# A change to a kernel

A Trainium2 kernel in raw Bass. Each change is traced through the code before it is run; then its result is given, and at the end why.

## The inputs

From the reference program:

~~~python
D_MODEL = 1024
BATCH = 1
SEQ = 256
DEPTH = 2
GRID_W = 64
CTX_LEN = 256
HEAD_DIM = 64
A_HEADS = 4
A_VDIM = 2 * HEAD_DIM
A_WIDTH = A_HEADS * A_VDIM
B_HEADS = 8
B_KV_HEADS = 2
B_REP = B_HEADS // B_KV_HEADS
B_WIDTH = B_HEADS * HEAD_DIM
A_Q_COLS = A_HEADS * 2 * HEAD_DIM
A_K_COLS = A_HEADS * 2 * HEAD_DIM
A_V_COLS = A_WIDTH
B_Q_COLS = B_HEADS * HEAD_DIM
B_K_COLS = B_KV_HEADS * HEAD_DIM
B_V_COLS = B_KV_HEADS * HEAD_DIM
IN_COLS = A_Q_COLS + A_K_COLS + A_V_COLS + B_Q_COLS + B_K_COLS + B_V_COLS
IN_SPLITS = (A_Q_COLS,
             A_Q_COLS + A_K_COLS,
             A_Q_COLS + A_K_COLS + A_V_COLS,
             A_Q_COLS + A_K_COLS + A_V_COLS + B_Q_COLS,
             A_Q_COLS + A_K_COLS + A_V_COLS + B_Q_COLS + B_K_COLS)
MIX_WIDTH = A_WIDTH + B_WIDTH
CONV_WIDTH = 3
MLP_HIDDEN = 4 * D_MODEL
ROPE_THETA = 10000.0
ROPE_FREQS = HEAD_DIM // 4
Q_BLOCK = 128
N_EVEN = (DEPTH + 1) // 2
N_ODD = DEPTH // 2
N_MOD = 6
EPS = 1e-6
DEPTH_2 = 1
def setup_inputs(seed=0):
    out = dict(first_inputs(seed))
    for name, value in second_inputs(seed + 1).items():
        if name != "x":
            out[name + "_2"] = value
    return out
def setup_inputs(seed=0):
    import zlib
    import numpy as np
    out = dict(_drawn_inputs(seed))
    spreads = {}
    factors = {'diff_lambda': 8.0,
     'diff_subln_g': 8.0,
     'q_norm_g': 8.0,
     'k_norm_g': 8.0,
     'conv_b': 8.0,
     'moba_q_gain_2': 5.832,
     'moba_k_gain_2': 4.59,
     'ffn_norm_g_2': 8.0,
     'peer_w_q_2': 3.982,
     'peer_sub_keys_2': 3.956,
     'peer_u_2': 4.364,
     'peer_v_2': 3.966}
    for name, (base, spread) in spreads.items():
        noise = np.random.default_rng([zlib.crc32(name.encode()), seed]).standard_normal(out[name].shape)
        drawn = base * np.exp(spread * noise) if base else spread * noise
        out[name] = __import__('jax').numpy.asarray(drawn.astype(out[name].dtype))
    for name, factor in factors.items():
        out[name] = (out[name] * factor).astype(out[name].dtype)
    return out
~~~

## The kernel

This version passes the check below. Parts that the changes do not touch are left out, as marked.

~~~python
from contextlib import ExitStack, contextmanager
import numpy as np
import concourse.bass as bass
from concourse import mybir
F32 = mybir.dt.float32
F32R = mybir.dt.float32r
U32 = mybir.dt.uint32
ALU = mybir.AluOpType
ACT = mybir.ActivationFunctionType
AX_X = mybir.AxisListType.X
P = 128
T = 256
D = 1024
KC = D // P
RING = 4
TRIP = 8
UNIT = 1024
# ... lines 18 to 50 left out
FIRST_UNIT = {}
N_UNITS = 0
for _name, _n in STAGES:
    FIRST_UNIT[_name] = N_UNITS
    N_UNITS += _n
LATE_UNIT = [FIRST_UNIT[f"ada_mid{_n}"] + _k for _n in range(N_PROJ) for _k in range(len(late_after(_n)))]
# ... lines 57 to 60 left out
IS_SPLIT = [_name in SPLIT_STAGES for _name, _n in STAGES for _ in range(_n)]
SPLIT_NO = np.cumsum(IS_SPLIT).tolist()
# ... lines 63 to 77 left out
DEC = 384
SH1, SC1, G1, SH2, SC2, G2 = range(0, 48, 8)
LATE_ROW_ORDER = [*range(12), 14, 15, 16, 17, 12, 13, 18, 19]
# ... lines 81 to 87 stand in the diff
def groups_before(k):
    return range(-(-4 * k // 5), min(GROUPS, -(-4 * (k + 1) // 5)))
def tokens_gated(k):
# ... lines 91 to 96 left out
class Count:
    def __init__(self):
        self.n, self.i, self.per = 0, None, 0
    def add(self, k=1):
        self.n += k
        return self.now()
    def now(self):
        return self.n if self.i is None else self.i * self.per + self.n
# ... lines 105 to 115 left out
def build(nc, stream, x_t, x_rows, ctx_t, params, consts, decay, lam_in, rel_bias, onehot, dist_mask, ada_rows, ln_rows,
          bias_rows, out):
    with ExitStack() as ctx:
# ... lines 119 to 127 left out
        ring = sb("ring", [P, RING, UNIT])
        ring_hi = sb("ring_hi", [P, RING, UNIT], F32R)
        arena = sb("arena", [P, N_EXP * T])
        late = sb("late", [P, 4096])
        resid = sb("resid", [P, 2, D])
# ... lines 133 to 138 left out
        small = sb("small", [P, 160])
# ... lines 140 to 144 left out
        h_lo = rounded("h_lo", "h", [P, KC, T])
# ... lines 146 to 150 left out
        def param(name, k=0, n=1):
            a = PARAM[name] + k
            return par[:, a:a + n]
        def const(name, n=P):
            return cst[:, CONST[name]:CONST[name] + n]
# ... lines 156 to 164 left out
        ln_at = [area(21504, 2, D), area(27648, 2, D)]
        xn = area(23552, 2, D)
# ... lines 167 to 176 left out
        h_hi_1 = arena_r[:, 10752:12800].rearrange("p (a b) -> p a b", a=KC)
        h_hi_2 = arena_r[:, 19456:21504].rearrange("p (a b) -> p a b", a=KC)
# ... lines 179 to 215 left out
        bias = late[:, 0:2048].rearrange("p (h k) -> p h k", h=8)
# ... lines 217 to 231 left out
        nmax, sums, inv = small[:, 0:32], small[:, 32:64], small[:, 64:96]
        lam2, nlam, gsub = small[:, 96:98], small[:, 98:99], small[:, 99:100]
        mqg = small[:, 100:101]
        sc1p = small[:, 104:120].rearrange("p (k c) -> p k c", c=2)
# ... lines 236 to 247 stand in the diff
        landed = [sem(f"landed{s}") for s in range(RING)]
        hi_ready = sem("hi_ready")
        lo_ready = [sem(f"lo_ready{s}") for s in range(RING)]
        units_begun = sem("units_begun")
        full = [sem(f"full{b}") for b in range(8)]
        emptied = [sem(f"emptied{b}") for b in range(8)]
# ... lines 254 to 261 left out
        h_dve = sem("h_dve")
        h_act = sem("h_act")
# ... lines 264 to 267 left out
        stat_ready = sem("stat_ready")
        dev_ready = sem("dev_ready")
        scale_ready = sem("scale_ready")
        affine = sem("affine")
        x_ready = sem("x_ready")
        x_squared = sem("x_squared")
        pool_step = sem("pool_step")
        resid_done = sem("resid_done")
# ... lines 276 to 307 left out
        mark = {}
        def at_trip(i, per, value):
            return value if i is None else i * per + value
        def unit_hi(act, u, i=None):
            s = u % RING
            act.wait_ge(landed[s], at_trip(i, 16 * TRIP // RING, 16 * (u // RING + 1)))
            act.activation(ring_hi[:, s, :], ring[:, s, :], ACT.Copy).then_inc(hi_ready, 1)
        def unit_lo(eng, u, i=None):
            s = u % RING
            eng.wait_ge(hi_ready, at_trip(i, TRIP, SPLIT_NO[u]))
            eng.tensor_tensor(ring_lo[:, s, :], ring[:, s, :], ring_hi[:, s, :],
                              ALU.subtract).then_inc(lo_ready[s], 1)
        block = ctx.enter_context(nc.Block())
        @block.tensor
        def _(pe):
            fills = [Count() for _ in range(8)]
            n_squared = Count()
            def start_fill(b):
                if fills[b].i is not None:
                    assert fills[b].n > 0
                if fills[b].n:
                    pe.wait_ge(emptied[b], fills[b].now())
# ... lines 330 to 333 left out
            def split_unit(u, i=None):
                pe.wait_ge(hi_ready, at_trip(i, TRIP, SPLIT_NO[u]))
                return ring_hi[:, u % RING, :], ring_lo[:, u % RING, :]
            def wait_unit_lo(u, i=None):
                pe.wait_ge(lo_ready[u % RING], at_trip(i, TRIP // RING, SPLIT_IN_SLOT[u]))
            def k_tile(u, rhs, bank, i=None, at=0, done=True):
# ... lines 340 to 348 left out
                if done:
                    m.then_inc(full[bank], 1)
                    fills[bank].add()
            def h_tile(u, h_hi, bank, i=None):
                w_hi, w_lo = split_unit(u, i)
                start_fill(bank)
                for w, x in ((w_hi, h_hi), (w_hi, h_lo), (w_lo, h_hi)):
                    if w is w_lo:
                        wait_unit_lo(u, i)
                    for kc in range(KC):
                        begin = w is w_hi and x is h_hi and kc == 0
                        m = pe.matmul(ps[:, bank, 0:T], w[:, kc * P:(kc + 1) * P], x[:, kc, :], start=begin,
                                      stop=w is w_lo and kc == KC - 1)
                        if begin:
                            m.then_inc(units_begun, 1)
                m.then_inc(full[bank], 1)
                fills[bank].add()
# ... lines 366 to 389 stand in the diff
                for n in range(2):
                    w_hi, _ = split_unit(u + n)
                    for kc in range(KC):
                        m = pe.matmul(ps[:, 4 + n, 0:T], w_hi[:, kc * P:(kc + 1) * P], h_lo[:, kc, :], start=False,
# ... lines 394 to 398 left out
            def rows_product(w, x, tt, halves=(0, 1), start=False, stop=False, begin=False):
                for half in halves:
                    b = 2 * tt + half
                    m = pe.matmul(ps[:, b, :], x[:, tt * P:(tt + 1) * P], w[:, half * 512:(half + 1) * 512], start=start,
                                  stop=stop, skip_group_check=True)
                    if begin and half == halves[0]:
                        m.then_inc(units_begun, 1)
                    if stop:
                        m.then_inc(full[b], 1)
            def rows_unit(u, x_hi, x_lo, wait_hi, wait_lo, i=None, first=False):
                w_hi, w_lo = split_unit(u, i)
# ... lines 410 to 413 left out
                rows_product(w_hi, x_lo, 1)
                rows_product(w_hi, x_lo, 0)
                wait_unit_lo(u, i)
                rows_product(w_lo, x_hi, 0)
                rows_product(w_lo, x_hi, 1)
            def rows_group(u, x_his, x_los, waits_hi, waits_lo):
# ... lines 420 to 463 stand in the diff
                pe.matmul(shape, lhs, rhs, start=True, stop=True).then_inc(full[bank], 1)
                fills[bank].add()
            def bias_row():
# ... lines 467 to 481 left out
            def early_columns(g):
                pe.wait_ge(emptied[EARLY_BANKS[g]], fills[EARLY_BANKS[g]].now())
# ... lines 484 to 515 left out
            def late_unit(k, columns=True):
# ... lines 517 to 520 left out
                w_hi, w_lo = split_unit(LATE_UNIT[k])
# ... lines 522 to 779 left out
            h_tiles("conv_in", 8, h_hi_1)
            with rolled(pe, 2, [(fills[4], 4), (fills[5], 4)]) as i:
                for n in range(8, 16):
                    h_tile(FIRST_UNIT["conv_in"] + n, h_hi_1, 4 + n % 2, i)
# ... lines 784 to 788 left out
            h_tiles("in2_qk", 16, h_hi_2)
# ... lines 790 to 884 left out
            h_tiles("peer_q", 16, h_hi_3)
# ... lines 886 to 952 left out
        def _(act):
# ... lines 954 to 1027 left out
            def exp_a(m):
                for i in range(2):
                    c = 2 * (m % 2) + i
                    act.activation(ps[:, c, :], ps[:, c, :], ACT.Exp, bias=nmax[:, c:c + 1], scale=SCALE,
                                   accum_out=sums[:, c:c + 1]).then_inc(exp_ready, 1)
            def exp_b(m):
                c = m % 4
                act.activation(ps[:, c, :], ps[:, c, :], ACT.Exp, bias=nmax[:, c:c + 1], scale=SCALE,
                               accum_out=sums[:, c:c + 1]).then_inc(exp_ready, 1)
# ... lines 1037 to 1040 left out
            for m in range(MAPS + 2):
# ... lines 1042 to 1053 left out
                if m == A_MAPS:
                    act.wait_ge(row_out, 16)
                    toeplitz = bass.AP(bias_rows.tensor, bias_rows.offset, [[1, P], [DIST, 8], [1, T]])
                    act.dma_start(bias, toeplitz).then_inc(bias_in, 16)
                    act.dma_start(resid[:, :, :], x_rows.rearrange("t p d -> p t d")).then_inc(x_rows_in, 16)
                    act.wait_ge(h_dve, 2)
                    act.wait_ge(h_act, 2)
# ... lines 1061 to 1064 left out
                if m == HEADS_AT - 2:
                    act.wait_ge(o_ready, 1)
                    act.activation(sq[:, 0:4, :], o_a, ACT.Square).then_inc(squared, 1)
                if m == HEADS_AT:
                    roots(8)
# ... lines 1070 to 1079 stand in the diff
                act.activation(xn[:, tt, half * 512:(half + 1) * 512], ps[:, b, :], ACT.Identity,
                               scale=row_scale[:, tt:tt + 1], **kw).then_inc(emptied[b], 1)
            def to_features(dst, src, kc, scale, bias_):
                kw = {} if bias_ is None else {"bias": bias_[:, kc:kc + 1]}
# ... lines 1084 to 1105 stand in the diff
                    deviation(0)
                    if r:
                        act.wait_ge(resid_done, r)
# ... lines 1109 to 1141 stand in the diff
                def hidden(j):
                    b = 4 + j % 2
                    act.wait_ge(full[b], drains[b].add())
                    act.activation(hid[:, j % 4, :], ps[:, b, 0:T], ACT.Relu).then_inc(emptied[b], 1)
                    act.wait_ge(emptied[b], drains[b].now())
                    act.activation(hid2[:, j % 4, :], hid[:, j % 4, :], ACT.Square).then_inc(hid_ready, 1)
# ... lines 1148 to 1162 left out
            def split_and_drain(stage, n, dst, func=ACT.Copy, i=None, ahead=True):
                if ahead:
                    unit_hi(act, FIRST_UNIT[stage] + n + 2, i)
                drain(4 + n % 2, dst, func)
# ... lines 1167 to 1213 left out
            def exp_m(m):
# ... lines 1215 to 1217 left out
                act.activation(ps[:, b, 0:nk], ps[:, b, 0:nk], ACT.Exp, bias=nmax[:, c:c + 1],
                               accum_out=sums[:, c:c + 1]).then_inc(exp_ready, 1)
# ... lines 1220 to 1276 left out
        def _(dve):
            steps = Count()
            reads = {b: Count() for b in (0, 1, 2, 3, 6, 7)}
            def step(ins):
                ins.then_inc(dve_step, 1)
                steps.add()
            def settle():
                dve.wait_ge(dve_step, steps.now())
            def filled(b):
                dve.wait_ge(full[b], reads[b].add())
# ... lines 1287 to 1531 left out
            for m in range(MAPS + 3):
# ... lines 1533 to 1548 left out
                if m >= 4 and m % 2 == 0:
# ... lines 1550 to 1554 left out
                    if hd == 3:
                        dve.wait_ge(emptied[6], reads[6].n)
# ... lines 1557 to 1562 left out
            def wait_branch(name):
                dve.wait_ge(emptied[4], mark[name][0])
                dve.wait_ge(emptied[5], mark[name][1])
            def fold(ln, md, sc, sh):
# ... lines 1567 to 1569 left out
                step(dve.tensor_tensor(gs, g, exps, ALU.mult))
                step(dve.tensor_tensor(bs, b, exps, ALU.mult))
                settle()
                step(dve.tensor_tensor(bs, bs, mod[md][:, sh:sh + 8, 0], ALU.add))
# ... lines 1574 to 1596 stand in the diff
                        dve.wait_ge(scale_ready, n_scale.add())
                    else:
                        step(m)
                        settle()
# ... lines 1601 to 1640 stand in the diff
                to_h(scale, bias_, h_hi)
            def layer_norm(gate):
# ... lines 1643 to 1669 stand in the diff
                    dve.wait_ge(hid_ready, n_hid.add())
                    dve.tensor_copy(hid_hi[:, j % 4, :], hid2[:, j % 4, :]).then_inc(hid_hi_ready, 1)
                    dve.wait_ge(hid_hi_ready, n_hid.now())
                    dve.tensor_tensor(hid_lo[:, j % 4, :], hid2[:, j % 4, :], hid_hi[:, j % 4, :],
                                      ALU.subtract).then_inc(hid_lo_ready, 1)
                for j in range(3):
                    unit_lo(dve, u0 + 2 + j)
                    hidden(j)
                with rolled(dve, 7, [(n_hid, 4)]) as i:
                    for j in range(3, 7):
                        hidden(j)
# ... lines 1681 to 1686 stand in the diff
            split_hidden(FIRST_UNIT["mlp0"])
            fold(1, 1, SC1, SH1)
            dve.wait_ge(resid_done, 1)
# ... lines 1690 to 1695 left out
            for kc in range(KC):
                if kc == 0:
                    unit_lo(dve, FIRST_UNIT["conv_in"] + 2)
                b, fill = conv_bank(3 * kc)
                dve.wait_ge(emptied[b], fill)
                b, fill = conv_bank(3 * kc + 1)
                dve.wait_ge(full[b], fill)
# ... lines 1703 to 1710 stand in the diff
                for tap in (1, 2):
                    settle()
# ... lines 1713 to 1727 stand in the diff
            split_hidden(FIRST_UNIT["mlp1"])
            dve.wait_ge(resid_done, 3)
            dve.wait_ge(ln_rows_in[3], 32)
            def block1_x(tt, half):
                b = 2 * tt + half
                c = slice(half * 512, (half + 1) * 512)
                step(dve.scalar_tensor_tensor(out=ps[:, b, :], in0=ps[:, b, :], scalar=mean_var[:, tt, 0:1],
                                              in1=ln_at[1][:, 0, c], op0=ALU.subtract, op1=ALU.mult))
                settle()
                dve.scalar_tensor_tensor(out=ps[:, b, :], in0=ps[:, b, :], scalar=row_scale[:, tt:tt + 1],
                                         in1=ln_at[1][:, 1, c], op0=ALU.mult, op1=ALU.add).then_inc(x_ready, 1)
                dve.wait_ge(x_ready, n_x.add())
            gate = g_rows[1][:, 1, :]
# ... lines 1741 to 1751 stand in the diff
                    filled(tt)
                    dve.tensor_copy(dst, ps[:, tt, :]).then_inc(emptied[tt], 1)
            flat_z = zz.rearrange("p a b -> p (a b)")
            def norm_mqk(f, inverse):
                dst = flat_z[:, 2048 + 512 * f:2048 + 512 * (f + 1)]
# ... lines 1757 to 1776 left out
            dve.wait_ge(emptied[7], reads[7].n)
# ... lines 1778 to 1821 left out
            dve.wait_ge(emptied[7], reads[7].n)
# ... lines 1823 to 1831 left out
            for n in range(KC):
                b, fill = branch_bank("moba_out", n)
                dve.wait_ge(full[b], fill)
                if n == 0:
                    for q in (4, 5):
                        dve.wait_ge(emptied[q], mark["ret_out"][q - 4])
                src = ps[:, b, 0:T]
# ... lines 1839 to 1842 left out
                split_tile(src, merged_hi[:, n, :], merged_lo[:, n, :])
                dve.sem_inc(emptied[b], 1)
            def block2_x(tt, half):
                b = 2 * tt + half
# ... lines 1847 to 1852 stand in the diff
                    for g4 in range(2):
                        b = 2 * tt + g4
                        filled(b)
# ... lines 1856 to 1858 left out
            for b in range(4):
                dve.wait_ge(emptied[b], reads[b].n)
# ... lines 1861 to 1977 left out
            for tt in range(2):
                for half in range(2):
                    b = 2 * tt + half
                    dve.wait_ge(full[b], mark["experts"][b])
# ... lines 1982 to 1984 left out
        def _(pool):
            def units_lo(stage, trips, which=range(TRIP)):
                with pool.Fori(0, trips) as i:
                    for n in which:
                        unit_lo(pool, FIRST_UNIT[stage] + n, i)
            odd = range(1, TRIP, 2)
            for k in range(LATE_ADA):
                if k < MID_ADA or k % 4 != 3 or k == LATE_ADA - 1:
                    unit_lo(pool, LATE_UNIT[k])
            n_pool = Count()
            def residual(r):
                after = mark["rows", r]
# ... lines 1997 to 2036 stand in the diff
        def _(sp):
            def load(v, s):
                sp.dma_start(ring[:, s, :], stream[v]).then_inc(landed[s], 16)
            for s in range(RING):
                load(s, s)
            with sp.Fori(1, N_UNITS // RING) as r:
                for s in range(RING):
                    sp.wait_ge(units_begun, r * RING + (s + 2 - RING))
                    load(r * RING + s, s)
            for v in range(N_UNITS // RING * RING, N_UNITS):
                sp.wait_ge(units_begun, v + 2 - RING)
                load(v, v % RING)
            for tt in range(2):
                sp.wait_ge(dve_rows, 2 * tt + 1)
                sp.dma_start(out[tt, :, 0:512], resid[:, tt, 0:512]).then_inc(stored, 16)
# ... lines 2052 to 2079 left out
    half = HEAD // 2
# ... lines 2081 to 2100 left out
def _units(a):
# ... lines 2102 to 2105 left out
    def mlp(w1, w2):
# ... lines 2107 to 2109 left out
    def rows(w):
# ... lines 2111 to 2157 left out
    def features(v):
        return np.ascontiguousarray(v.reshape(T, KC, P).transpose(2, 1, 0))
# ... lines 2160 to 2176 left out
~~~

## The check

Each version is built for the chip and then run in the instruction-level simulator with its race detector on. The run must end, and the outputs must be finite and agree with the reference within bounds. A version can fail by a data race, a semaphore race, a deadlock, NaN or inf, wrong values, a read of memory that it has not written, or a refusal by the build. The simulator fills memory that was never written with NaN and refuses most reads of bytes that still belong to an earlier tile. The race detector takes semaphore waits and drains, with what follows from them, as order. Queue order serves between TensorE's matmuls and transposes, except in the row-tile case below; on another engine it does not order a compute instruction's write after an earlier compute instruction's read, whatever the distance. It also counts as data races, when nothing orders them, two engines on one PSUM bank and 32-partition quadrant, reads included; two matmuls from different row tiles of one tiling mode into one bank and quadrant; and two Pool instructions in which different Q7 cores both read or both write the same 16 partitions, the cores being counted from each operand's start partition. A wait on an engine's compute instruction covers its earlier compute instructions. Most reads of SBUF or PSUM bytes last written under another tensor's name are refused, padding included.

## Change 1, to the kernel above

~~~diff
--- before.py
+++ after.py
@@ -81,7 +81,10 @@
 LATE_ROWS = [divmod(EARLY_ADA + 4 * _r, ADA_UNITS) for _r in LATE_ROW_ORDER]
 MIX_ORDER = (4, 5, 0, 1, 6, 2, 3, 7)
 MIX_TILES_AT = {4: 1, 5: 2, 0: 3, 1: 3, 6: 4, 2: 5, 3: 5, 7: 6}
-FIRST_ORDER = (0, 1, 2, 4, 3, 5, 6, 7)
+TURN_ORDER = (0, 1, 4, 5, 2, 3, 6, 7)
+FIRST_ORDER = (0, 4, 1, 5, 2, 6, 3, 7)
+TURN_BANKS = (6, 7, 0, 1)
+ACT_TILES = 6
 GROUP = 4
 def is_gate_row(at):
     return at // 8 * 8 in (G1, G2)
@@ -236,12 +239,16 @@
         gs, bs = small[:, 120:128], small[:, 128:136]
         mean_var = small[:, 136:140].rearrange("p (t a) -> p t a", t=2)
         row_scale, row_shift = small[:, 140:142], small[:, 142:144]
-        row_sums, eps_col = small[:, 144:146], small[:, 146:147]
+        row_sums, eps_col = small[:, 144:148].rearrange("p (t a) -> p t a", t=2), small[:, 148:149]
+        root_shift = small[:, 149:151]
         exps = small[:, 152:160]
         ps = ctx.enter_context(nc.psum_tensor("ps", [P, 8, 512], F32))
+        turn_ps = [ps[:, TURN_BANKS[kc // 2], kc % 2 * T:(kc % 2 + 1) * T] for kc in range(KC)]
         iota_ps = ps[:, 3, 0:P]
         bn = ps[:, 4, 384:408].rearrange("p (t a b) -> p t a b", t=2, a=2)
-        dev_ps, root_ps = ps[:, 5, 408:410], ps[:, 4, 410:412]
+        mean_ps = ps[:, 4, 412:416].rearrange("p (t a) -> p t a", t=2)
+        dev_ps = [ps[:, 5, 408:409], ps[:, 5, 409:410]]
+        root_ps = [ps[:, 7, 0:1], ps[:, 4, 410:411]]
         hot = ps[:, 0:4, :].rearrange("p b (n a) -> p (b n) a", a=TOPK)
         pick_u = ps[:, 7, P:2 * P].bitcast(U32)
         iota16_ps = ps[:, 7, 0:TOPK]
@@ -366,24 +373,20 @@
             n_norm = Count()
             def first_tiles(u, h_hi):
                 r = n_norm.n - 1
-                for n in range(2):
-                    w_hi, w_lo = split_unit(u + n)
-                    b = 4 + n
-                    start_fill(b)
-                    for w in (w_hi, w_lo):
-                        if w is w_lo:
+                for part in range(2):
+                    for n in range(2):
+                        w = split_unit(u + n)[part]
+                        b = 4 + n
+                        if part == 0:
+                            start_fill(b)
+                        else:
                             wait_unit_lo(u + n)
                         for kc in FIRST_ORDER:
-                            if n == 0 and w is w_hi:
-                                if kc == 0:
-                                    pe.wait_ge(h_act, 2 + 5 * r + 1)
-                                if kc < 4:
-                                    pe.wait_ge(h_dve, 2 + 5 * r + 2 + kc)
-                                else:
-                                    pe.wait_ge(h_act, 2 + 5 * r + 2 + kc - 4)
+                            if n == 0 and part == 0:
+                                pe.wait_ge(h_dve if kc < 4 else h_act, 2 + 4 * r + kc % 4 + 1)
                             m = pe.matmul(ps[:, b, 0:T], w[:, kc * P:(kc + 1) * P], h_hi[:, kc, :],
-                                          start=w is w_hi and kc == 0, stop=False)
-                            if n == 0 and w is w_hi and kc == 0:
+                                          start=part == 0 and kc == 0, stop=False)
+                            if n == 0 and part == 0 and kc == 0:
                                 m.then_inc(units_begun, 1)
                 for b in (0, 6, 7, 1):
                     pe.wait_ge(emptied[b], fills[b].now())
@@ -420,44 +423,39 @@
                 for k in range(GROUP):
                     w_hi, w_lo = split_unit(u + k)
                     waits_hi[k]()
-                    for halves in (((0, 1),) if k < GROUP - 1 else ((0,), (1,))):
-                        rows_product(w_hi, x_his[k], 0, halves, begin=k == 0)
-                        if halves[0] == 0:
-                            waits_lo[k]()
-                        rows_product(w_hi, x_los[k], 0, halves)
-                        if halves[0] == 0:
-                            wait_unit_lo(u + k)
-                        rows_product(w_lo, x_his[k], 0, halves, stop=k == GROUP - 1)
-                pieces = [(0, (0, 1)), (1, (0, 1)), (2, (0,)), (3, (0,)), (2, (1,)), (3, (1,))]
+                    rows_product(w_hi, x_his[k], 0, begin=k == 0)
+                    waits_lo[k]()
+                    rows_product(w_hi, x_los[k], 0)
+                    wait_unit_lo(u + k)
+                    rows_product(w_lo, x_his[k], 0, stop=k == GROUP - 1)
+                pieces = [(0, (0, 1)), (1, (0,)), (2, (0,)), (3, (0,)), (1, (1,)), (2, (1,)), (3, (1,))]
                 for k, halves in pieces:
                     w_hi, w_lo = split_unit(u + k)
-                    begin = (k, halves[0]) in ((1, 0), (2, 0), (3, 1))
+                    begin = (k, halves[0]) in ((1, 0), (2, 1), (3, 1))
                     rows_product(w_hi, x_his[k], 1, halves, begin=begin)
                     rows_product(w_hi, x_los[k], 1, halves)
                     rows_product(w_lo, x_his[k], 1, halves, stop=k == GROUP - 1)
                 for b in range(4):
                     fills[b].add()
             def turn_rows():
+                def turn(tt, order):
+                    for kc in order:
+                        if tt == 1 and kc % 4 == 0:
+                            pe.wait_ge(emptied[2 + kc // 4], rows[2 + kc // 4])
+                        b = TURN_BANKS[kc // 2]
+                        if kc % 2 == 0:
+                            start_fill(b)
+                        t = pe.transpose(turn_ps[kc][:, tt * P:(tt + 1) * P], xn[:, tt, kc * P:(kc + 1) * P], const("ident"))
+                        if kc % 2 == 1:
+                            t.then_inc(full[b], 1)
+                            fills[b].add()
+                    mark["turned", n_norm.n, tt] = [fills[b].n for b in range(8)]
+                rows = [fills[b].n for b in range(4)]
+                mark["rows", n_norm.n] = rows
                 for b in (0, 1):
-                    pe.wait_ge(emptied[b], fills[b].now())
-                for b in (6, 7):
-                    start_fill(b)
-                for kc in range(KC):
-                    b = 6 + kc // 4
-                    t = pe.transpose(ps[:, b, kc % 4 * P:(kc % 4 + 1) * P], xn[:, 0, kc * P:(kc + 1) * P], const("ident"))
-                    if kc % 4 == 3:
-                        t.then_inc(full[b], 1)
-                        fills[b].add()
-                mark["rows", n_norm.n] = [fills[b].n for b in range(4)]
-                for kc in range(KC):
-                    b = kc // 4
-                    if kc % 4 == 0:
-                        pe.wait_ge(emptied[2 + b], fills[2 + b].now())
-                    t = pe.transpose(ps[:, b, kc % 4 * P:(kc % 4 + 1) * P], xn[:, 1, kc * P:(kc + 1) * P], const("ident"))
-                    if kc % 4 == 3:
-                        t.then_inc(full[b], 1)
-                        fills[b].add()
-                mark["turned", n_norm.n] = [fills[b].n for b in range(8)]
+                    pe.wait_ge(emptied[b], rows[b])
+                turn(0, range(KC))
+                turn(1, TURN_ORDER)
                 n_norm.add()
             def one(bank, lhs, rhs, shape):
                 start_fill(bank)
@@ -1070,10 +1068,10 @@
             for n in range(KC):
                 unit_hi(act, FIRST_UNIT["attn_out"] + n)
             n_centred = Count()
-            n_norm, n_stat, n_scale = Count(), Count(), Count()
+            n_norm, n_stat, n_scale, n_square = Count(), Count(), Count(), Count()
             def deviation(tt):
                 act.wait_ge(stat_ready, n_stat.add())
-                act.activation(dev_ps[:, tt:tt + 1], mean_var[:, tt, 1:2], ACT.Sqrt, bias=eps_col).then_inc(dev_ready, 1)
+                act.activation(dev_ps[tt], mean_var[:, tt, 1:2], ACT.Sqrt, bias=eps_col).then_inc(dev_ready, 1)
             def scaled_row(tt, half, shifted):
                 kw = {"bias": row_shift[:, tt:tt + 1]} if shifted else {}
                 b = 2 * tt + half
@@ -1084,22 +1082,25 @@
                 return act.activation(dst, src, ACT.Identity, scale=scale[:, kc:kc + 1], **kw)
             def norm_to_h(scale, bias_, h_hi, u_next, rms=False):
                 r = n_norm.n
-                before = mark["rows", r]
-                after = mark["turned", r]
                 if rms:
                     def root_mean_square(tt):
-                        act.wait_ge(x_ready, 4 * (r - 3) + 2 * tt + 2)
-                        act.activation(xn[:, 1, :].rearrange("p (a b) -> p a b", a=2), ps[:, 2 * tt:2 * tt + 2, :], ACT.Square,
-                                       accum_out=row_sums[:, tt:tt + 1]).then_inc(x_squared, 1)
-                        act.wait_ge(x_squared, 2 * (r - 3) + tt + 1)
-                        act.activation(root_ps[:, tt:tt + 1], row_sums[:, tt:tt + 1], ACT.Sqrt, scale=1.0 / D,
-                                       bias=eps_col).then_inc(dev_ready, 1)
+                        for half in range(2):
+                            b = 2 * tt + half
+                            act.wait_ge(x_ready, 4 * (r - 3) + b + 1)
+                            act.activation(xn[:, 1, half * 512:(half + 1) * 512], ps[:, b, :], ACT.Square,
+                                           accum_out=row_sums[:, tt, half:half + 1]).then_inc(x_squared, 1)
+                            act.wait_ge(x_squared, n_square.add())
+                            if half == 0:
+                                act.activation(root_shift[:, tt:tt + 1], row_sums[:, tt, 0:1], ACT.Identity, scale=1.0 / D,
+                                               bias=eps_col).then_inc(x_squared, 1)
+                                n_square.add()
+                        act.activation(root_ps[tt], row_sums[:, tt, 1:2], ACT.Sqrt, scale=1.0 / D,
+                                       bias=root_shift[:, tt:tt + 1]).then_inc(dev_ready, 1)
                     def keep(tt):
                         for half in range(2):
                             act.activation(resid[:, tt, half * 512:(half + 1) * 512], ps[:, 2 * tt + half, :], ACT.Copy)
                     if r == 3:
                         deviation(0)
-                        deviation(1)
                     root_mean_square(0)
                     keep(0)
                 else:
@@ -1109,33 +1110,35 @@
                 act.wait_ge(scale_ready, n_scale.add())
                 for half in range(2):
                     scaled_row(0, half, not rms)
+                def high_parts(tt, ks):
+                    full_at = mark["turned", r, tt]
+                    for kc in ks:
+                        b = TURN_BANKS[kc // 2]
+                        if kc % 2 == 0:
+                            act.wait_ge(full[b], full_at[b])
+                        m = to_features(h_hi[:, kc, tt * P:(tt + 1) * P], turn_ps[kc][:, tt * P:(tt + 1) * P], kc, scale, bias_)
+                        if tt == 1:
+                            m.then_inc(h_act, 1)
+                        elif kc % 2 == 1:
+                            m.then_inc(emptied[b], 1)
+                high_parts(0, range(ACT_TILES))
                 if rms:
+                    if r == 3:
+                        deviation(1)
                     root_mean_square(1)
-                unit_hi(act, u_next)
-                for q in range(2):
-                    b = 6 + q
-                    act.wait_ge(full[b], after[b])
-                    for k in range(4):
-                        here = ps[:, b, k * P:(k + 1) * P]
-                        m = to_features(here, here, 4 * q + k, scale, bias_)
-                    m.then_inc(affine, 1)
-                if not rms:
+                else:
                     deviation(1)
                 act.wait_ge(scale_ready, n_scale.add())
                 scaled_row(1, 1, not rms)
-                act.wait_ge(affine, 3 * r + 1)
-                act.activation(h_hi[:, 0:4, 0:P], ps[:, 6, :].rearrange("p (a b) -> p a b", a=4),
-                               ACT.Copy).then_inc(h_act, 1)
-                act.wait_ge(full[1], after[1])
-                for k in range(4):
-                    to_features(h_hi[:, 4 + k, P:T], ps[:, 1, k * P:(k + 1) * P], 4 + k, scale, bias_).then_inc(h_act, 1)
-                for k in range(4):
-                    here = ps[:, 1, k * P:(k + 1) * P]
-                    m = to_features(here, here, 4 + k, scale, bias_)
-                m.then_inc(affine, 1)
-                unit_hi(act, u_next + 1)
+                high_parts(1, range(4, KC))
+                act.wait_ge(h_act, 2 + 4 * r + 4)
+                if bias_ is not None:
+                    for kc in range(4, KC):
+                        m = to_features(turn_ps[kc], turn_ps[kc], kc, scale, bias_)
+                    m.then_inc(affine, 1)
                 if rms:
                     keep(1)
+                act.wait_ge(hi_ready, SPLIT_NO[u_next + 1])
                 n_norm.add()
             def mlp(l):
                 u0 = FIRST_UNIT[f"mlp{l}"]
@@ -1574,23 +1577,27 @@
             n_cent, n_norm, n_dev, n_x = Count(), Count(), Count(), Count()
             def halves(a, tt, half):
                 return a[:, tt, half * 512:(half + 1) * 512]
-            def summed_row(tt, half, gate):
+            def summed_row(tt, half, gate, between=None):
                 b = 2 * tt + half
                 filled(b)
                 step(dve.tensor_tensor(ps[:, b, :], ps[:, b, :], gate[:, half * 512:(half + 1) * 512], ALU.mult))
                 settle()
+                if between is not None:
+                    between()
                 step(dve.scalar_tensor_tensor(out=ps[:, b, :], in0=halves(resid, tt, half), scalar=ALPHA, in1=ps[:, b, :],
                                               op0=ALU.mult, op1=ALU.add))
                 settle()
                 step(dve.bn_stats(out=bn[:, tt, half, :], in_=ps[:, b, :]))
             def variance_of_row(tt):
                 settle()
-                dve.bn_aggr(out=mean_var[:, tt, :], in_=bn[:, tt, :, :].rearrange("p a b -> p (a b)")).then_inc(stat_ready, 1)
+                both = bn[:, tt, :, :].rearrange("p a b -> p (a b)")
+                dve.bn_aggr(out=mean_var[:, tt, :], in_=both).then_inc(stat_ready, 1)
+                step(dve.bn_aggr(out=mean_ps[:, tt, :], in_=both))
                 dve.wait_ge(stat_ready, n_stat.add())
             def scale_of_row(tt, shifted=True, signal=True):
                 dve.wait_ge(dev_ready, n_dev.add())
                 src = dev_ps if shifted or not signal else root_ps
-                m = dve.reciprocal(row_scale[:, tt:tt + 1], src[:, tt:tt + 1])
+                m = dve.reciprocal(row_scale[:, tt:tt + 1], src[tt])
                 if not shifted:
                     if signal:
                         m.then_inc(scale_ready, 1)
@@ -1601,40 +1608,51 @@
                     return
                 step(m)
                 settle()
-                dve.scalar_tensor_tensor(out=row_shift[:, tt:tt + 1], in0=mean_var[:, tt, 0:1], scalar=-1.0,
+                dve.scalar_tensor_tensor(out=row_shift[:, tt:tt + 1], in0=mean_ps[:, tt, 0:1], scalar=-1.0,
                                          in1=row_scale[:, tt:tt + 1], op0=ALU.mult, op1=ALU.mult).then_inc(scale_ready, 1)
                 dve.wait_ge(scale_ready, n_scale.add())
             n_scale, n_stat = Count(), Count()
-            def high_part_of_row0(h_hi):
-                dve.wait_ge(affine, 3 * n_norm.n + 2)
-                dve.tensor_copy(h_hi[:, 4:8, 0:P], ps[:, 7, :].rearrange("p (a b) -> p a b", a=4)).then_inc(h_dve, 1)
+            def features(dst, src, kc, scale, bias_):
+                if bias_ is None:
+                    return dve.tensor_scalar(dst, src, scale[:, kc:kc + 1], None, ALU.mult)
+                return dve.tensor_scalar(dst, src, scale[:, kc:kc + 1], bias_[:, kc:kc + 1], ALU.mult, ALU.add)
+            def high_parts_of_row0(scale, bias_, h_hi):
+                full_at = mark["turned", n_norm.n, 0]
+                for kc in range(ACT_TILES, KC):
+                    b = TURN_BANKS[kc // 2]
+                    if kc % 2 == 0:
+                        dve.wait_ge(full[b], full_at[b])
+                    m = features(h_hi[:, kc, 0:P], turn_ps[kc][:, 0:P], kc, scale, bias_)
+                    if kc % 2 == 1:
+                        m.then_inc(emptied[b], 1)
             def to_h(scale, bias_, h_hi):
                 r = n_norm.n
-                reads[6].add()
-                reads[7].add()
-                def features(dst, src, kc):
-                    if bias_ is None:
-                        return dve.tensor_scalar(dst, src, scale[:, kc:kc + 1], None, ALU.mult)
-                    return dve.tensor_scalar(dst, src, scale[:, kc:kc + 1], bias_[:, kc:kc + 1], ALU.mult, ALU.add)
-                filled(0)
+                full_at = mark["turned", r, 1]
+                for b in TURN_BANKS:
+                    reads[b].add(2)
                 for kc in range(4):
-                    features(h_hi[:, kc, P:T], ps[:, 0, kc * P:(kc + 1) * P], kc).then_inc(h_dve, 1)
-                for kc in range(4):
-                    here = ps[:, 0, kc * P:(kc + 1) * P]
-                    step(features(here, here, kc))
-                settle()
-                dve.wait_ge(h_dve, 2 + 5 * r + 5)
-                reads[1].add()
-                def low(bank, ks, ts):
-                    dve.tensor_tensor(h_lo[:, ks, ts], ps[:, bank, :].rearrange("p (a b) -> p a b", a=4), h_hi[:, ks, ts],
-                                      ALU.subtract).then_inc(emptied[bank], 1)
-                low(0, slice(0, 4), slice(P, T))
-                dve.wait_ge(h_act, 2 + 5 * r + 1)
-                low(6, slice(0, 4), slice(0, P))
-                low(7, slice(4, 8), slice(0, P))
-                dve.wait_ge(affine, 3 * r + 3)
-                dve.wait_ge(h_act, 2 + 5 * r + 5)
-                low(1, slice(4, 8), slice(P, T))
+                    b = TURN_BANKS[kc // 2]
+                    if kc % 2 == 0:
+                        dve.wait_ge(full[b], full_at[b])
+                    features(h_hi[:, kc, P:T], turn_ps[kc][:, P:T], kc, scale, bias_).then_inc(h_dve, 1)
+                dve.wait_ge(h_dve, 2 + 4 * r + 4)
+                if bias_ is not None:
+                    for kc in range(4):
+                        step(features(turn_ps[kc], turn_ps[kc], kc, scale, bias_))
+                    settle()
+                for q, b in enumerate(TURN_BANKS):
+                    if q == 2:
+                        dve.wait_ge(h_act, 2 + 4 * r + 4)
+                        if bias_ is not None:
+                            dve.wait_ge(affine, r + 1)
+                    if bias_ is not None:
+                        dve.tensor_tensor(h_lo[:, 2 * q:2 * q + 2, :], ps[:, b, :].rearrange("p (a b) -> p a b", a=2),
+                                          h_hi[:, 2 * q:2 * q + 2, :], ALU.subtract).then_inc(emptied[b], 1)
+                    else:
+                        for kc in (2 * q, 2 * q + 1):
+                            m = dve.scalar_tensor_tensor(out=h_lo[:, kc, :], in0=turn_ps[kc], scalar=scale[:, kc:kc + 1],
+                                                         in1=h_hi[:, kc, :], op0=ALU.mult, op1=ALU.subtract)
+                        m.then_inc(emptied[b], 1)
                 n_norm.add()
             def row_to_h(half_of_row1, scale, bias_, h_hi):
                 half_of_row1.then_inc(emptied[2], 1)
@@ -1643,27 +1661,27 @@
                 summed_row(0, 0, gate)
                 summed_row(0, 1, gate)
                 variance_of_row(0)
-                summed_row(1, 0, gate)
-                scale_of_row(0)
+                summed_row(1, 0, gate, lambda: scale_of_row(0))
                 summed_row(1, 1, gate)
                 variance_of_row(1)
-                high_part_of_row0(h_hi_1)
+                high_parts_of_row0(gs, bs, h_hi_1)
                 scale_of_row(1)
                 row_to_h(dve.tensor_scalar(halves(xn, 1, 0), ps[:, 2, :], row_scale[:, 1:2], row_shift[:, 1:2], ALU.mult,
                                            ALU.add), gs, bs, h_hi_1)
             def scaled_x(tt):
                 return dve.tensor_scalar(halves(xn, 1, 0), ps[:, 2, :], row_scale[:, 1:2], None, ALU.mult)
-            def rms_norm(x_of, g, h_hi, before_last=None):
+            def rms_norm(x_of, g, h_hi, between=None):
+                gain = param(g, 0, 8)
                 x_of(0, 0)
                 x_of(0, 1)
-                if before_last is not None:
-                    before_last()
+                if between is not None:
+                    between()
                 x_of(1, 0)
                 scale_of_row(0, shifted=False)
                 x_of(1, 1)
-                high_part_of_row0(h_hi)
+                high_parts_of_row0(gain, None, h_hi)
                 scale_of_row(1, shifted=False)
-                row_to_h(scaled_x(1), param(g, 0, 8), None, h_hi)
+                row_to_h(scaled_x(1), gain, None, h_hi)
             n_hid = Count()
             def split_hidden(u0):
                 def hidden(j):
@@ -1681,6 +1699,8 @@
                         unit_lo(dve, u0 + 2 * j, i)
                 hidden(31)
                 unit_lo(dve, u0 + 62)
+                unit_lo(dve, u0 + 63)
+            unit_lo(dve, FIRST_UNIT["attn_out"] + KC - 1)
             dve.wait_ge(x_rows_in, 16)
             fold(0, 0, SC2, SH2)
             layer_norm(g_rows[0][:, 0, :])
@@ -1703,8 +1723,8 @@
                 dve.tensor_tensor(conv_u[:, kc, 1:T + 1], ps[:, b, 0:T], conv_z[:, kc, :],
                                   ALU.mult).then_inc(emptied[b], 1)
                 dve.wait_ge(emptied[b], fill)
-                if kc == 0:
-                    unit_lo(dve, FIRST_UNIT["conv_in"] + 3)
+                if kc < KC - 1:
+                    unit_lo(dve, FIRST_UNIT["conv_in"] + 3 * kc + 3)
                 y_ps = ps[:, 6 + kc % 2, 0:T]
                 step(dve.tensor_scalar(y_ps, conv_u[:, kc, 0:T], param("conv_w", kc), param("conv_b", kc),
                                        ALU.mult, ALU.add))
@@ -1713,15 +1733,13 @@
                     step(dve.scalar_tensor_tensor(out=y_ps, in0=conv_u[:, kc, tap:tap + T],
                                                   scalar=param("conv_w", 8 * tap + kc), in1=y_ps,
                                                   op0=ALU.mult, op1=ALU.add))
-                if kc == 0:
-                    unit_lo(dve, FIRST_UNIT["conv_in"] + 4)
-                    unit_lo(dve, FIRST_UNIT["conv_in"] + 5)
                 settle()
                 b, fill = conv_bank(3 * kc + 2)
                 dve.wait_ge(emptied[b], fill)
                 step(dve.tensor_tensor(y_ps, y_ps, conv_z[:, 16 + kc, :], ALU.mult))
                 settle()
                 split_tile(y_ps, conv_hi[:, kc, :], conv_lo[:, kc, :])
+            unit_lo(dve, FIRST_UNIT["conv_out"] + KC - 1)
             fold(2, 1, SC2, SH2)
             dve.wait_ge(resid_done, 2)
             layer_norm(g_rows[1][:, 0, :])
@@ -1741,11 +1759,13 @@
             summed_row(0, 0, gate)
             summed_row(0, 1, gate)
             variance_of_row(0)
-            summed_row(1, 0, gate)
             scale_of_row(0, shifted=False, signal=False)
-            summed_row(1, 1, gate)
-            variance_of_row(1)
-            rms_norm(block1_x, "mix_g", h_hi_2, lambda: scale_of_row(1, shifted=False, signal=False))
+            def second_row():
+                summed_row(1, 0, gate)
+                summed_row(1, 1, gate)
+                variance_of_row(1)
+                scale_of_row(1, shifted=False, signal=False)
+            rms_norm(block1_x, "mix_g", h_hi_2, second_row)
             for v in range(3):
                 for tt in range(2):
                     dst = rv[:, tt, 512 * v:512 * (v + 1)] if v < 2 else mv[:, tt, :]
@@ -1847,6 +1867,7 @@
                 filled(b)
                 dve.tensor_tensor(ps[:, b, :], ps[:, b, :], halves(resid, tt, half), ALU.add).then_inc(x_ready, 1)
                 dve.wait_ge(x_ready, n_x.add())
+            unit_lo(dve, FIRST_UNIT["out2"] + KC - 1)
             rms_norm(block2_x, "ffn_g", h_hi_3)
             for un in range(2):
                 for tt in range(2):
@@ -1997,40 +2018,69 @@
                 pool.wait_ge(ln_rows_in[r], 32)
                 for b in range(4):
                     pool.wait_ge(emptied[b], after[b])
-                g, b = ln_at[r % 2][:, 0, :], ln_at[r % 2][:, 1, :]
-                for tt in range(2):
-                    pool.tensor_tensor(resid[:, tt, :], xn[:, tt, :], g, ALU.mult).then_inc(pool_step, 1)
+                pieces = [slice(512 * q, 512 * (q + 1)) for q in range(4)]
+                x, new = xn.rearrange("p t d -> p (t d)"), resid[:, :, :].rearrange("p t d -> p (t d)")
+                g, b = (ln_at[r % 2][:, k, :] for k in range(2))
+                for q, c in enumerate(pieces):
+                    half = slice(512 * (q % 2), 512 * (q % 2 + 1))
+                    pool.tensor_tensor(new[:, c], x[:, c], g[:, half], ALU.mult).then_inc(pool_step, 1)
                     n_pool.add()
-                pool.wait_ge(pool_step, n_pool.now())
-                for tt in range(2):
-                    m = pool.tensor_tensor(resid[:, tt, :], resid[:, tt, :], b, ALU.add)
-                m.then_inc(resid_done, 1)
+                    yield
+                for q, c in enumerate(pieces):
+                    half = slice(512 * (q % 2), 512 * (q % 2 + 1))
+                    pool.wait_ge(pool_step, n_pool.now())
+                    m = pool.tensor_tensor(new[:, c], new[:, c], b[:, half], ALU.add)
+                    if q == 3:
+                        m.then_inc(resid_done, 1)
+                    yield
+            def first_parts(stage):
+                for n in range(2):
+                    u = FIRST_UNIT[stage] + n
+                    pool.wait_ge(landed[u % RING], 16 * (u // RING + 1))
+                    pool.tensor_copy(ring_hi[:, u % RING, :], ring[:, u % RING, :]).then_inc(hi_ready, 1)
+                    unit_lo(pool, u)
             def mlp_lo(l, r):
                 u0 = FIRST_UNIT[f"mlp{l}"]
-                unit_lo(pool, u0)
-                unit_lo(pool, u0 + 1)
-                residual(r)
-                unit_lo(pool, u0 + 5)
-                unit_lo(pool, u0 + 7)
-                with pool.Fori(0, 7) as i:
+                pieces = residual(r)
+                def piece():
+                    next(pieces)
+                first_parts(f"mlp{l}")
+                for n in (5, 7):
+                    unit_lo(pool, u0 + n)
+                    piece()
+                for n in (9, 11, 13, 15, 17, 19):
+                    unit_lo(pool, u0 + n)
+                    piece()
+                with pool.Fori(0, 5) as i:
                     for n in odd:
-                        unit_lo(pool, u0 + 8 + n, i)
-            units_lo("attn_out", 1)
+                        unit_lo(pool, u0 + 20 + n, i)
+                unit_lo(pool, u0 + 61)
+            for n in range(KC - 1):
+                unit_lo(pool, FIRST_UNIT["attn_out"] + n)
             mlp_lo(0, 0)
-            for n in range(2):
-                unit_lo(pool, FIRST_UNIT["conv_in"] + n)
-            residual(1)
-            for n in range(6, 8):
-                unit_lo(pool, FIRST_UNIT["conv_in"] + n)
-            with pool.Fori(0, 3) as i:
+            pieces = residual(1)
+            first_parts("conv_in")
+            for n in range(3, 24):
+                if n % 3:
+                    unit_lo(pool, FIRST_UNIT["conv_in"] + n)
+                if n % 3 == 2 or n == 4:
+                    next(pieces)
+            for n in range(KC - 1):
+                unit_lo(pool, FIRST_UNIT["conv_out"] + n)
+            mlp_lo(1, 2)
+            first_parts("in2_qk")
+            for n in range(2, 8):
+                unit_lo(pool, FIRST_UNIT["in2_qk"] + n)
+            with pool.Fori(0, 5) as i:
                 for n in range(8, 16):
-                    unit_lo(pool, FIRST_UNIT["conv_in"] + n, i)
-            mlp_lo(1, 2)
-            units_lo("in2_qk", 6)
+                    unit_lo(pool, FIRST_UNIT["in2_qk"] + n, i)
             for n in range(20, 24):
                 unit_lo(pool, FIRST_UNIT["in2_gates"] + n)
-            units_lo("out2", 1)
-            units_lo("peer_q", 2)
+            for n in range(KC - 1):
+                unit_lo(pool, FIRST_UNIT["out2"] + n)
+            first_parts("peer_q")
+            for n in range(2, 16):
+                unit_lo(pool, FIRST_UNIT["peer_q"] + n)
             units_lo("peer_u", 16)
             units_lo("peer_v", 16, odd)
         @block.sync
~~~

### Trace

1. Diff in order.
- Constants: `TURN_ORDER`, new `FIRST_ORDER`, `TURN_BANKS = (6, 7, 0, 1)`, `ACT_TILES = 6`.
- `small`: `row_sums` 144:148, `eps_col` 148:149, `root_shift` 149:151. PSUM: `mean_ps` bank 4 cols 412:416, `dev_ps` bank 5 cols 408 and 409, `root_ps` bank 7 col 0 and bank 4 col 410, `turn_ps` 256-column tiles.
- PE: `first_tiles` order and `h_dve`/`h_act` counts at 4 per norm; `rows_group` pieces; `turn_rows` two passes per bank.
- ACT: `root_mean_square` by halves, `deviation(1)` moved, `high_parts`, no `unit_hi` for `u_next` and `u_next + 1`, final `hi_ready` wait.
- DVE: `between` callbacks, `mean_ps` copy, `high_parts_of_row0`, new `to_h`, extra `unit_lo` calls, `second_row` in norm 3.
- Pool: `residual` as generator, `first_parts` incrementing `hi_ready`, redistributed `unit_lo`.

2. `small` layout. 144..147, 148, 149..150 lie below `exps` at 152, with no overlap. Bank 4: `bn` ends at 408, root at 410, mean at 412..415. Disjoint.

3. `rows_group`. Begins are (0,0) in row 0, then (1,0), (2,1), (3,1). The slot of unit G+1 is reloaded by v = G+5 after `units_begun >= G+3`, raised by piece (2,(1,)), which follows piece (1,(1,)) on PE. The slot of G+2 is reloaded after (3,1), which follows (2,(1,)). Matmuls start and complete in program order, as the Trainium skill's TensorE page states, so each slot is finished before its reload.

4. `turn_rows`. Row 0: kc 0,1 to bank 6; 2,3 to bank 7; 4,5 to bank 0; 6,7 to bank 1. Row 1 uses columns 128..255 of each tile, after `start_fill(b)`. Are the row 0 fills released? ACT increments `emptied` at kc 1, 3, 5 (banks 6, 7, 0) and DVE at kc 7 (bank 1). The `emptied[2]` wait comes at kc 0 and `emptied[3]` at kc 4, matching the `xn` halves. Can an engine still read bank 6 as PE writes it? No: `emptied[6]` rides on the second of ACT's two reads there.

5. `to_h`. DVE writes banks 6 and 7 in place after `full` of row 1, which follows ACT's row 0 reads through `emptied`. For banks 0 and 1 it waits `h_act >= 2 + 4r + 4` and `affine >= r + 1`. ACT raises `affine` once per layer norm, r = 0, 1, 2, giving 1, 2, 3. `first_tiles` waits 2+4r+1..+4 on each semaphore, matching four increments each. The rms case skips `affine` on both sides.

6. Is `hi_ready` racy with both Pool and ACT incrementing? For mlp0 unit 0 (v = G+4 after a last group at G), `landed` follows `units_begun >= G+2`, meaning piece (1,0) began. PE by then passed all four `split_unit` waits, so ACT's increments through G+3 are in. ACT's next increments follow its wait on `SPLIT_NO[u_next + 1]`. Where the last stage's PE calls are left out, this rests on the printed group form. No race is shown.

7. Lo-part coverage. Mlp on Pool: 0, 1, 5, 7, 9..19 odd, 21..59 odd from five trips, 61; DVE adds 63 to 2, 3, 4 and the evens. Conv_in: Pool 0, 1, then n not divisible by 3 from 4 to 23; DVE 2 and 3, 6, ..., 21. All 24 are covered. Generator steps: 2 + 6 = 8 in mlp; conv_in has n = 4, 5, 8, 11, 14, 17, 20, 23, also 8. There are 8 yields, so `resid_done` is issued.

8. Layer norm counts, r = 0. DVE: `variance_of_row(0)` raises `stat_ready`; ACT `deviation(0)` raises `dev_ready` to 1; DVE's `scale_of_row(0)` waits 1 and raises `scale_ready`. ACT writes `xn` row 0 and the high parts, then `deviation(1)`. DVE reaches `variance_of_row(1)` and `high_parts_of_row0`, then waits `dev_ready >= 2`. Both sides meet. Norms 1 and 2 repeat this.

9. Norm 3 (`mix_g`), with `dev_ready` at base B = 6 on entry. DVE in order:
 - `variance_of_row(0)`, then `scale_of_row(0, shifted=False, signal=False)`: waits B+1.
 - `x_of(0, 0)`, `x_of(0, 1)`: `x_ready` reaches 1 and 2.
 - `second_row()`: sums row 1, `variance_of_row(1)`, then `scale_of_row(1, shifted=False, signal=False)`: waits B+2.
 - `x_of(1, 0)`.
 - `scale_of_row(0, shifted=False)`: waits B+3, then its reciprocal increments `scale_ready`.

10. ACT in norm 3, in order: `if r == 3: deviation(0)` gives B+1. `root_mean_square(0)` waits for `x_ready` 1 and 2 and gives B+2. `keep(0)`. Then `act.wait_ge(scale_ready, n_scale.add())`. Only after that come `scaled_row`, `high_parts(0, ...)` and `if r == 3: deviation(1)`, which would give B+3, then `root_mean_square(1)` for B+4.

11. Can DVE's B+2 wait be met by the intended producer? No: it passes on the root of row 0's squares, and the reciprocal takes `dev_ps[1]` as norm 2 left it. ACT has no pending write to that word, as its `deviation(1)` lies behind the `scale_ready` wait, so no concurrent access arises here.

12. Can the B+3 wait pass? It needs `deviation(1)`, behind ACT's `scale_ready` wait. The increment for that wait is the reciprocal behind DVE's B+3 wait. Could another call supply `scale_ready`? The calls with `signal=False` are the ones the diff exempts from the signal: the printed line is `if signal: m.then_inc(scale_ready, 1)`, and their branch steps and settles instead. Earlier norms' increments were consumed by ACT's matched `n_scale` count: two per layer norm on both sides. Could another `dev_ready` increment exist? The two printed sites are `deviation` and the root. The before version had `deviation(0)` and `deviation(1)` both ahead of the root, giving B+3 before the `scale_ready` wait; that supply is removed. ACT and DVE wait on each other in every schedule.

13. The remaining pieces behind them do not help: PE's `turn_rows` waits `emptied[0]` from ACT's `scaled_row`, and Pool's `first_parts("in2_qk")` supplies neither semaphore.

14. Weighing. Norms 0 to 2, the bank reuse and the `hi_ready` handover close on printed waits. Norm 3 has a cycle that is certain: DVE at `dev_ready` B+3, ACT at `scale_ready`. The stale `dev_ps[1]` value would only matter if the run got further. The forecast is a run that stops in norm 3.

Verdict before the run: it deadlocks (chance of passing: 4 in 100).

### Result

The version deadlocked.

~~~text
DeadlockException: Deadlock detected!
simulate(): machine quiescent with 27 timeline(s) still parked — deadlock:
  core 0 I-10083: parked on SemWait { wait: SyncWait { sync_type: semaphore, id: 146, ant_name: Some("scale_ready"), wait_mode: sem_ge_imm, wait_value: Some(7), wait_reg: None }, receive_overhead_ns: 8 }
  core 0 I-12521: parked on SemWait { wait: SyncWait { sync_type: semaphore, id: 145, ant_name: Some("dev_ready"), wait_mode: sem_ge_imm, wait_value: Some(9), wait_reg: None }, receive_overhead_ns: 7 }
[cut]
~~~

## Trying a fix

Steps 9, 10 and 12 found it: B = 6, so `dev_ready` 9 is DVE's B+3 wait and `scale_ready` 7 is ACT's. Calling `scale_of_row(0, shifted=False)` before `between()` matches ACT's deviation, root, deviation, root order and also cures step 11's premature read of `dev_ps[1]`.

~~~diff
--- before.py
+++ after.py
@@ -1675,8 +1675,8 @@
                 x_of(0, 0)
                 x_of(0, 1)
+                scale_of_row(0, shifted=False)
                 if between is not None:
                     between()
                 x_of(1, 0)
-                scale_of_row(0, shifted=False)
                 x_of(1, 1)
                 high_parts_of_row0(gain, None, h_hi)
~~~

Norm 3's waits become 7, 8, 9, 10 for `deviation(0)`, row 0's root, `deviation(1)` and row 1's root. `second_row` now overlaps ACT's row 0 scaling and high parts; the printed banks, `resid` rows and arena ranges are disjoint, and `block1_x(0, ...)` has finished with `row_scale`. Norm 4 takes the same order without a new dependency. Left-out storage and a later race hidden by the stop remain the risk, but the printed counts close. Chance of passing: 85 in 100.

The patched version passed the check.

The pass confirms that the run ends and agrees with the reference; the patched version was not run on a chip. The patch cures the fault. It gives up an overlap: in norms 3 and 4, row 1's first work on DVE no longer comes before the wait for row 0's root. The forecast's "without a new dependency" is false for norm 4: `x_of(1, 0)` now follows the `dev_ready` wait in `scale_of_row(0, shifted=False)`.

## Why change 1 failed

The deciding rule comes from the code: `dve.wait_ge(dev_ready, n_dev.add())` gives successive waits successive counts, and a wait passes on the count alone, whichever event raised it. Before the change, ACT ran `deviation(0)` and `deviation(1)` ahead of the first root, so the third wait had its increment before ACT stopped for `scale_ready`.

A chip would hang too (not run): the Trainium skill's page on debugging hangs names an unsatisfiable set of semaphore waits as a cause.

The trace in hindsight. The forecast of a deadlock was right, and steps 9, 10 and 12 decided it. Step 6 leaned in part on left-out PE calls and said so; the patched version keeps that handover and passes, which settles that doubt for the checker. Step 11's old `dev_ps[1]` was a second fault behind the same order of calls; in the patched version `deviation(1)` supplies the count that DVE awaits before it reads that word.

To carry over. When a producer's increment is moved behind a handshake on another engine, list both engines' increments and waits on the shared counters in order, including calls that wait without signalling, and check which event each value stands for.
